# A change to a kernel

A Trainium2 kernel in Tile. Each change is traced through the code before it is run; then its result is given, and at the end why.

## The inputs

From the reference program:

~~~python
D_MODEL = 1024
BATCH = 1
SEQ = 512
DEPTH = 2
CTX_LEN = 256
GRID_W = 64
D_FF = 2816
N_MOD = 9
EPS = 1e-6
ROPE_BASE = 10000.0
Q_BLOCK = 128
MLA_HEADS = 8
MLA_NOPE = 64
MLA_ROPE = 32
MLA_V = 64
MLA_Q_LORA = 384
MLA_KV_LORA = 256
CONV_CH = 512
CONV_WIDTH = 31
HEAD_DIM = 64
GQA_HEADS = 8
GQA_KV_HEADS = 2
NA_HEADS = 8
WIN_H = 8
WIN_W = 16
EVEN_KV_COLS = MLA_KV_LORA + MLA_ROPE
EVEN_CONV_OFF = EVEN_KV_COLS + MLA_Q_LORA
EVEN_COLS = EVEN_CONV_OFF + 2 * CONV_CH
GQA_KV_W = GQA_KV_HEADS * HEAD_DIM
GQA_Q_W = GQA_HEADS * HEAD_DIM
NA_W = NA_HEADS * HEAD_DIM
ODD_KV_COLS = 2 * GQA_KV_W + 2 * NA_W
ODD_COLS = ODD_KV_COLS + GQA_Q_W + NA_W
MIX_OUT = MLA_HEADS * MLA_V + CONV_CH
kernel_name = "hybrid_conv_mla_gqa_natten_dit_block"
_drawn_inputs = setup_inputs
def setup_inputs(seed: int = 0) -> dict:
    key = jax.random.key(seed)
    k_x, k_c, k_ctx, k_cc, k_layers = jax.random.split(key, 5)
    inputs = {
        "x": jax.random.normal(k_x, (BATCH, SEQ, D_MODEL), jnp.float32),
        "c": jax.random.normal(k_c, (BATCH, D_MODEL), jnp.float32),
        "ctx": jax.random.normal(k_ctx, (BATCH, CTX_LEN, D_MODEL), jnp.float32),
        "c_ctx": jax.random.normal(k_cc, (D_MODEL,), jnp.float32),
    }
    layer_keys = jax.random.split(k_layers, DEPTH)
    for i in range(DEPTH):
        inputs.update(_layer_params(layer_keys[i], i))
    return inputs
def setup_inputs(seed=0):
    import zlib
    import numpy as np
    out = dict(_drawn_inputs(seed))
    spreads = {}
    factors = {'ctx': 3.265,
     'l0_mod_b': 3.49,
     'l0_ffn1_norm': 8.0,
     'l0_mix_norm': 8.0,
     'l0_mla_q_norm': 8.0,
     'l0_mla_w_uq': 3.418,
     'l0_mla_kv_norm': 8.0,
     'l0_mla_q_gain': 8.0,
     'l0_mla_k_gain': 8.0,
     'l0_conv_glu_b': 29.136,
     'l0_conv_dw_b': 30.141,
     'l0_conv_ln_g': 41.557,
     'l0_conv_ln_b': 38.529,
     'l0_ffn2_norm': 8.0,
     'l1_mod_b': 4.047,
     'l1_ffn1_norm': 8.0,
     'l1_mix_norm': 8.0,
     'l1_gqa_q_gain': 26.163,
     'l1_gqa_k_gain': 8.0,
     'l1_na_q_gain': 8.0,
     'l1_na_k_gain': 8.0,
     'l1_na_rpb': 57.869,
     'l1_ffn2_norm': 31.92}
    for name, (base, spread) in spreads.items():
        noise = np.random.default_rng([zlib.crc32(name.encode()), seed]).standard_normal(out[name].shape)
        drawn = base * np.exp(spread * noise) if base else spread * noise
        out[name] = __import__('jax').numpy.asarray(drawn.astype(out[name].dtype))
    for name, factor in factors.items():
        out[name] = (out[name] * factor).astype(out[name].dtype)
    return out
~~~

## The kernel

This version passes the check below. Parts that the changes do not touch are left out, as marked.

~~~python
from contextlib import ExitStack
import numpy as np
import concourse.bass as bass
import concourse.tile as tile
from concourse import mybir
F32 = mybir.dt.float32
F32R = mybir.dt.float32r
AF = mybir.ActivationFunctionType
ALU = mybir.AluOpType
AX = mybir.AxisListType
D = 1024
DFF = 2816
NF = DFF // 128
NL = 512
NC = 256
NT = NL + NC
# ... lines 17 to 21 left out
CW = NL + NC + 15
C1 = NL + 15
MLA_SCALE = 96.0 ** -0.5
HD_SCALE = 64.0 ** -0.5
NEG = -1.0e30
LNREG = ((0, 512, 0), (512, 768, C1))
# ... lines 28 to 35 left out
QNP = (0, 0, 0)
Q3 = 0
QN_E = lambda nc: nc.vector
# ... lines 39 to 45 left out
QTV = True
ROPE_E = lambda nc, i: nc.vector
DT = (0, 0, 0, 0, 0, 0, 99, 0)
PT = (0, 0, 0, 0, 0, 0, 99, 0)
TAPT = (0, 2, 4, 5)
PTAPT = (0, 2, 4)
LR, LT, LV = 2, 4, 7
ORD = "SLXTRHMUVB"
HD = 0
NLATE = 3
# ... lines 56 to 61 stand in the diff
BA = 1
SPLIT = (0, 1, 2, 4)
QUART = (2, 4, 6, 7)
QUART6 = (2, 4, 5, 6)
_COLS = {}
def _cols():
    if _COLS:
        return _COLS
    off = 0
    for name, n in (
        ("modb0", 72), ("modb1", 72), ("nrm0", 24), ("nrm1", 24), ("sel", 8), ("sel4", 4),
        ("kvg", 2), ("qg", 3), ("gq96", 1), ("gk96", 1), ("glub", 8), ("dw", 124), ("dwb", 4),
        ("lng", 4), ("lnb", 4), ("gkr", 32), ("gqr", 32), ("cosm", 64), ("sinm", 64),
        ("gqq", 64), ("gqk", 64), ("naq", 64), ("nak", 64), ("cosh", 128), ("sinh", 128),
        ("ident", 128),
# ... lines 77 to 81 left out
class Kern:
    def __init__(self, tc, es, ins, out, dbg=None):
# ... lines 84 to 88 left out
        self.nc = tc.nc
        self.I = ins
        self.out = out
        self.dbg = dbg or {}
        self.uid = 0
        self.pdn = 0
        pool = lambda n, b, **k: es.enter_context(tc.tile_pool(name=n, bufs=b, **k))
        const = pool("const", 1)
        self.wr = pool("wr", 2)
        self.mr = pool("mr", 2)
# ... lines 99 to 106 stand in the diff
        nc = self.nc
        cols = _cols()
        self.sT = const.tile([128, 8, 32], F32, name="sT")
        nc.sync.dma_start(self.sT, ins["cT"])
        nc.scalar.activation(self.sT, self.sT, AF.Silu)
        self.small = const.tile([128, cols["_n"][0]], F32, name="small")
        nc.scalar.dma_start(self.small, ins["small"])
        self.sl = pool("sl", 1)
        self.rb = const.tile([128, NT], F32, name="rb")
# ... lines 116 to 121 stand in the diff
        nc.vector.memset(self.ones, 1.0)
        self.epst = const.tile([128, 1], F32, name="epst")
        nc.vector.memset(self.epst, EPS)
        self.identr = const.tile([128, 128], F32R, name="identr")
        nc.vector.tensor_copy(self.identr, self.col("ident"))
        self.gcomb = const.tile([128, 1], F32, name="gcomb")
        self.nagq = const.tile([128, 64], F32, name="nagq")
        self.evflip = 0
    def col(self, name):
        o, n = _cols()[name]
        return self.small[:, o:o + n]
# ... lines 133 to 135 left out
    def area(self, tag):
        w = AREA_D if tag[0] == "D" else AREA
        return self.sl.tile([128, w], F32, name=self.nm(tag + "_"), tag=tag)
    def rows(self, tags, w, n=8, per=2):
        if isinstance(tags, str):
            tags = [tags + str(i) for i in range(4)]
        ts = [self.area(t) for t in tags[:(n + per - 1) // per]]
        return [ts[i // per][:, (i % per) * w:(i % per + 1) * w] for i in range(n)]
    def t768(self):
        return self.tmp.tile([128, CW + 1], F32, name=self.nm("t"), tag="t")[:, :NT]
    def mt(self):
        return self.mr.tile([128, 1024], F32, name=self.nm("m"), tag="m")
    def stat(self, n):
        if n <= 8:
            return self.sts.tile([128, 8], F32, name=self.nm("sm"), tag="sm")[:, :n]
        return self.st.tile([128, 96], F32, name=self.nm("st"), tag="st")[:, :n]
    def pda(self):
        return self.psa.tile([128, 1024], F32, name=self.nm("pa"), tag="pa")
    def pdb(self):
        return self.psb.tile([128, 1024], F32, name=self.nm("pb"), tag="pb")
    def pd(self):
        self.pdn += 1
        return self.pdb() if self.pdn % 3 == 0 else self.pda()
    def p1(self):
        return self.pss.tile([128, 512], F32, name=self.nm("p1"), tag="p1")
    def mm(self, out, l, r, st, sp):
        self.nc.tensor.matmul(out, l.bitcast(F32R), r.bitcast(F32R), start=st, stop=sp)
    def mmf(self, out, l, r, st, sp):
        self.nc.tensor.matmul(out, l, r, start=st, stop=sp)
    def tt(self, o, a, b, op, e=None):
        (e or self.nc.vector).tensor_tensor(o, a, b, op=op)
    def stt(self, o, a, s, b, op0, op1):
        self.nc.vector.scalar_tensor_tensor(o, a, s, b, op0=op0, op1=op1)
# ... lines 169 to 172 left out
    def unit(self, src, n, pin=lambda i: i, r=None):
        r = self.raw(src, n) if r is None else r
        hi = self.ws.tile([128, 1024], F32R, name=self.nm("wh"), tag="wh")[:, :n]
        lo = self.ws.tile([128, 1024], F32R, name=self.nm("wl"), tag="wl")[:, :n]
        pin(self.nc.scalar.copy(hi, r))
        pin(self.nc.vector.tensor_tensor(lo, r, hi.bitcast(F32), op=ALU.subtract))
        return hi, lo
    def pcopy(self, o, a, s=1.0):
        self.nc.gpsimd.tensor_scalar(o, a, s, 1.0, op0=ALU.mult, op1=ALU.mult)
    def evac(self, o, a):
        self.evflip ^= 1
        if self.evflip:
            self.nc.scalar.copy(o, a)
        else:
            self.nc.vector.tensor_copy(o, a)
    def split(self, hi, lo, src, he="act"):
        hr = hi.bitcast(F32R)
        if he == "act":
            self.nc.scalar.copy(hr, src)
# ... lines 192 to 195 left out
        self.tt(lo.bitcast(F32R), src, hi, ALU.subtract)
    def rstd(self, ss, n, inv_n, mul=None, pin=lambda i: i):
        nc = self.nc
        v = self.stat(n)
        s = self.stat(n)
        r = self.stat(n)
        t = self.stat(n)
        if isinstance(inv_n, float):
            inv_n = [(lambda a: a, inv_n)]
        for sl, iv in inv_n:
            pin(nc.vector.tensor_scalar(sl(v), sl(ss), iv, EPS, op0=ALU.mult, op1=ALU.add))
        pin(nc.scalar.activation(s, v, AF.Sqrt))
        pin(nc.vector.reciprocal(r, s))
        pin(nc.vector.scalar_tensor_tensor(t, r, -0.5, v, op0=ALU.mult, op1=ALU.mult))
        pin(nc.vector.tensor_tensor(t, t, r, op=ALU.mult))
        pin(nc.vector.scalar_tensor_tensor(r, t, 1.5, r, op0=ALU.add, op1=ALU.mult))
        if mul is not None:
            pin(nc.vector.tensor_scalar(r, r, mul, None, op0=ALU.mult))
        return r
    def rb_from_acc(self, inv_n, nt, t0=0):
        for f in self.rb_steps(inv_n, nt, lambda i: i, self.t768, t0):
            f()
    def rb_steps(self, inv_n, nt, pin, buf, t0=0):
# ... lines 219 to 237 left out
        st = [f0, f1]
# ... lines 239 to 270 left out
    def mod_dve(self):
# ... lines 272 to 296 left out
        st = {}
# ... lines 298 to 350 left out
    def prep(self, d, lat_only, pin=None):
        for a, b, v in self.segs(lat_only):
            s = self.am[:, d, v:v + 1]
            if pin:
                hi, x = self.xh[d][:, a:b], self.xv[d][:, a:b]
# ... lines 356 to 360 left out
    def prep_rows(self, lat_only):
        W = 514 if lat_only else 770
        self.xh = self.rows("B", W)
        self.xl = self.rows("C", W)
    def prep_shift(self, L, m, lat_only):
        W = 514 if lat_only else 770
# ... lines 367 to 373 left out
    def ffn(self, win, wout, lat_only, after, mid=None, late=None, fill=(), raws=(), split=None):
        nc = self.nc
        nt = NL if lat_only else NT
        W = nt + 2
# ... lines 378 to 389 left out
        self.slots = 2 * NF + 8 * len(CHUNKS) - 2
        if lat_only:
            v2 = lambda p: p.rearrange("p (b n) -> p b n", b=2)[:, :, :256]
            r2 = lambda p: p[:, :512].rearrange("p (b n) -> p b n", b=2)
        else:
            v2 = lambda p: p[:, :768]
            r2 = lambda p: p
        pt = {}
# ... lines 398 to 506 left out
    def sweep(self, src, off, N, kper, tiles, first=None):
        nd = (len(tiles) + 1) // 2
        pds = [self.pd() for _ in range(nd)]
        pt = [pds[i // 2][:, (i % 2) * 512:(i % 2) * 512 + N] for i in range(len(tiles))]
        kept = []
        def part(k, kn, w, ts_):
            wh, wl = w
            for kk in range(kn):
                ws = slice(kk * N, (kk + 1) * N)
                for t in ts_:
                    ts = slice(t * 128, (t + 1) * 128)
                    for j, (h, w) in enumerate(((self.hh, wh), (self.hl, wh), (self.hh, wl))):
                        self.mm(pt[t], h[k + kk][:, ts], w[:, ws], k + kk == 0 and j == 0, k + kk == 7 and j == 2)
        for k in range(0, 8, kper):
            kn = min(kper, 8 - k)
            kept.append((k, kn, self.unit(src[:, off + k * N:off + (k + kn) * N], kn * N)))
            part(*kept[-1], tiles[:first])
        if first is not None:
            for a in kept:
                part(*a, tiles[first:])
        return pt
    def up_tile(self, ps, hi, lo, t, ws, c0, N):
        n = len(ws)
        ts = slice(t * 128, (t + 1) * 128)
        for k in range(n):
            wh, wl = ws[k]
            for j, (h, w) in enumerate(((hi, wh), (lo, wh), (hi, wl))):
                self.mm(ps[:, :N], h[k][:, ts], w[:, c0:c0 + N], k == 0 and j == 0, k == n - 1 and j == 2)
    def pin(self, ins):
        self.tc.keep_in_program_order(ins)
    def flow(self, items, wo, pre):
        nc = self.nc
        pin = self.pin
        st = {}
# ... lines 541 to 543 left out
        N = len(items)
        for i in range(N + LV):
            for o in ORD:
                if o == "B" and i + BA < N or o == "S" and i == 0:
                    for b in range(0 if o == "S" else i + BA, i + BA + (o == "B")):
# ... lines 549 to 553 left out
                elif o == "T" and LT <= i < N + LT:
                    P, _, m = st[i - LT]
                    pt = self.pdb()
                    for k in range(m // 128):
                        ks = slice(k * 128, (k + 1) * 128)
                        pin(nc.tensor.transpose(pt[:, ks], P[:, ks], self.col("ident")))
                    PT = self.t768()
                    pin(nc.scalar.copy(PT[:, :m], pt[:, :m]))
                    st[i - LT] = PT
                elif o == "R" and LR <= i < N + LR:
                    P, sm, m = st[i - LR]
                    ri = self.stat(1)
                    pin(nc.vector.reciprocal(ri, sm))
                    pin(nc.gpsimd.tensor_scalar(P[:, :m], P[:, :m], ri, 1.0, op0=ALU.mult, op1=ALU.mult))
                elif o == "M" and i < N:
                    if bias[i] is not None:
                        pin(nc.vector.tensor_tensor(ps[:, 0:256], ps[:, 0:256], bias.pop(i), op=ALU.add))
                    nm = self.stat(1)
                    pin(nc.vector.tensor_reduce(nm, ps[:, :n], axis=AX.X, op=ALU.max, negate=True))
                    P = self.t768()
                    sm = self.stat(1)
                    pin(nc.scalar.activation(P[:, :n], ps[:, :n], AF.Exp, bias=nm, accum_out=sm))
                    st[i] = (P, sm, n)
                elif o == "V" and i >= LV:
                    put.append(items[i - LV][2](st.pop(i - LV)))
# ... lines 579 to 587 left out
                elif o == "U" and i in pre:
                    self.pre.append(self.unit(wo[len(self.pre)], 1024, pin))
                elif o == "X" and i < N:
# ... lines 591 to 594 left out
    def pair_values(self, PT, second, col, v0, v1):
        self.PTs.append(PT)
# ... lines 597 to 601 left out
        for kt in range(n):
            for i, v in enumerate((v0[kt], v1[kt])):
                self.pin(self.nc.tensor.matmul(self.po[i * 64:(i + 1) * 64, col:col + 128], v,
# ... lines 605 to 616 left out
        pv = po.rearrange("p (a n) -> p a n", a=n)
        self.pin(self.nc.vector.tensor_copy(ov[r, :, 0, :], pv[0:64]))
        self.pin(self.nc.vector.tensor_copy(ov[r, :, 1, :], pv[64:128]))
    def rope_tables(self, gname, cname, sname, n, h):
        T = self.t768()[:, :4 * n * h].rearrange("p (i t j) -> p i t j", i=4, t=n)
        g = self.col(gname)
        cs = self.col(cname).rearrange("p (t j) -> p t j", t=n)
        sn = self.col(sname).rearrange("p (t j) -> p t j", t=n)
        g1 = g[:, :h].unsqueeze(1).broadcast_to((128, n, h))
        g2 = g[:, h:2 * h].unsqueeze(1).broadcast_to((128, n, h))
# ... lines 627 to 636 stand in the diff
            for k in range(8):
                ks = slice(k * 128, (k + 1) * 128)
                for i, (w, x) in enumerate(((wh, self.hh), (wh, self.hl), (wl, self.hh))):
                    for a, b in ((0, 512), (512, 768)):
                        self.mm(p[:, a:b], w[:, ks], x[k][:, a:b], k == 0 and i == 0, k == 7 and i == 2)
        sg = self.t768()
        gb = self.col("glub")
        nc.scalar.activation(sg, pp[1][:, :768], AF.Sigmoid, bias=gb[:, 4 + c:5 + c])
        yl = self.yb[c][:, 15:527].rearrange("p (r w) -> p w r", r=8)
        self.stt(yl, pp[0][:, 0:512].rearrange("p (w r) -> p w r", r=8), gb[:, c:c + 1],
                 sg[:, 0:512].rearrange("p (w r) -> p w r", r=8), ALU.add, ALU.mult)
        self.stt(self.yb[c][:, 15 + C1:15 + C1 + NC], pp[0][:, 512:768], gb[:, c:c + 1], sg[:, 512:768], ALU.add, ALU.mult)
    def conv_taps(self, c, lo, hi, pool, pin=lambda i: i):
# ... lines 650 to 652 left out
        dw = self.col("dw")[:, c * 31:(c + 1) * 31]
        for w in range(lo, hi):
            yw = y[:, w:w + CW]
            if w == 0:
                pin(nc.scalar.activation(cv, yw, AF.Identity, bias=self.col("dwb")[:, c:c + 1], scale=dw[:, 0:1]))
            elif pool:
                t = self.ctmp or self.mt()[:, :CW]
                pin(nc.gpsimd.tensor_scalar(t, yw, dw[:, w:w + 1], 1.0, op0=ALU.mult, op1=ALU.mult))
                pin(nc.gpsimd.tensor_tensor(cv, cv, t, op=ALU.add))
            else:
                pin(nc.vector.scalar_tensor_tensor(cv, yw, dw[:, w:w + 1], cv, op0=ALU.mult, op1=ALU.add))
    def conv_ln(self):
# ... lines 665 to 667 left out
        def mean(a, b, o):
# ... lines 669 to 671 left out
            def f():
                for c in range(4):
                    y = cv[c][:, o:o + b - a]
                    pin(nc.vector.scalar_tensor_tensor(y, mu, -1.0 / 512, y, op0=ALU.mult, op1=ALU.add))
            return f
        def sq(c):
            t = self.acc if c == 0 else self.mt()
            for a, b, o in LNREG:
                pin(nc.scalar.activation(t[:, a:b], cv[c][:, o:o + b - a], AF.Square))
            if c:
                pin(nc.gpsimd.tensor_tensor(self.acc, self.acc, t[:, :NT], op=ALU.add))
        def scale(c):
# ... lines 684 to 686 left out
        rb = self.rb_steps(1.0 / 512, NT, pin, self.mt)
        mm = lambda i: (rb[i](), rb[i + 1])[1]
        st = [lambda r=r: mean(*r) for r in LNREG]
        st += [lambda c=c: sq(c) for c in range(4)]
        st += [lambda: mm(0), lambda: None, lambda: mm(2), lambda: mm(4)]
        st += [lambda c=c: scale(c) for c in range(4)]
        return st
    def conv_act(self):
        nc = self.nc
        ops = []
        for c0, th, tl in ((0, "E0", "E1"), (2, "D2", "D3")):
            ss = []
            for c in (c0, c0 + 1):
                z = self.cv[c]
                s = self.t768()
                g = self.col("lng")[:, c:c + 1]
                bb = self.col("lnb")[:, c:c + 1]
                nc.scalar.activation(s[:, 0:512].rearrange("p (w r) -> p r w", r=8),
                                     z[:, 0:512].rearrange("p (r w) -> p r w", r=8), AF.Silu, bias=bb, scale=g)
                nc.scalar.activation(s[:, 512:768], z[:, C1:C1 + 256], AF.Silu, bias=bb, scale=g)
                ss.append(s)
            hi = self.rows([th], NT, 2)
            lo = self.rows([tl], NT, 2)
            for i in range(2):
                self.split(hi[i], lo[i], ss[i], CONVHI)
                ops.append((hi[i], lo[i]))
        return ops
    def even_mixer(self):
        nc = self.nc
        self.yb = self.rows(["D0", "D1"], YW, 4)
# ... lines 717 to 729 stand in the diff
            nc.vector.tensor_copy(natA[t], pt[t][:, 0:256])
            nc.vector.tensor_copy(kr[:, t, :], pt[t][:, 256:288])
# ... lines 732 to 741 stand in the diff
        d3 = [(3, w) for w in range(TAPS3, 31)]
        def taps(i):
            for q, n in ((pq, PT[i]), (tq, DT[i])):
# ... lines 745 to 787 stand in the diff
            p = self.pd()
            self.up_tile(p, ckh, ckl, t, wk, 0, 512)
            self.up_tile(p[:, 512:1024], ckh, ckl, t, wk, 512, 512)
            (nc.scalar.copy if EVB[1] else nc.vector.tensor_copy)(K[t][:, :, 0:64], h8(p[:, 0:512]))
            nc.scalar.copy(V[t], p[:, 512:1024])
            sq = self.t768()
            nc.scalar.activation(sq[:, 0:512], p[:, 0:512], AF.Square)
            if i == 0:
                sK = self.stat(16)
            nc.vector.tensor_reduce(sK[:, i * 8:i * 8 + 8], h8(sq[:, 0:512]), axis=AX.X, op=ALU.add)
# ... lines 798 to 818 stand in the diff
            p = (self.p1() if pin == self.pin else self.pdb())[0:96, 0:384]
            nat, hi, lo = (K, kth, ktl) if j < 2 else (Q, qth, qtl)
            t0 = (j % 2) * 3
            cs = slice(t0 * 128, t0 * 128 + 384)
            hi, lo = hi[:, cs], lo[:, cs]
            for t in range(3):
                pin(nc.tensor.transpose(p[:, t * 128:(t + 1) * 128], nat[t0 + t][:, h, :], self.col("ident")))
            g = self.gcomb[0:96, :] if j < 2 else self.ones[0:96, 0:1]
            if HI_ACT:
                pin(nc.scalar.activation(hi.bitcast(F32R), p, AF.Copy, scale=g))
            else:
                pin(nc.vector.tensor_scalar(hi.bitcast(F32R), p, g, None, op0=ALU.mult))
            f = lambda: pin(nc.vector.scalar_tensor_tensor(lo.bitcast(F32R), p, g, hi, op0=ALU.mult, op1=ALU.subtract))
# ... lines 832 to 879 stand in the diff
                if 0 not in orow:
                    orow[0] = self.rows(["E2", "E3"], NT, 4)
                hi, lo = orow[0][j], orow[0][2 + j]
            else:
                hi, lo = self.rows([("D0", "D1")[j - 2]], NT, 2)
            pin(nc.scalar.copy(hi.bitcast(F32R), O[j]))
            pin(nc.vector.tensor_tensor(lo.bitcast(F32R), O[j], hi, op=ALU.subtract))
            return hi, lo
        orow = {}
        def mk(h, t):
            gs, n = (((0, 512, 0), (512, 768, 512)), 768) if t < 4 else (((512, 768, 0),), 256)
            kt0, nk = (0, 6) if t < 4 else (4, 2)
            def S():
                kth, ktl, qth, qtl = (b[0:96, :] for b in bufs[h % 3])
                ts = slice(t * 128, (t + 1) * 128)
                s = self.pda()
                for j, (q, k) in enumerate(((qth, kth), (qtl, kth), (qth, ktl))):
                    for a, b, o in gs:
                        self.pin(nc.tensor.matmul(s[:, o:o + b - a], q[:, ts].bitcast(F32R), k[:, a:b].bitcast(F32R),
                                                  start=j == 0, stop=j == 2))
                return s
            def V_(PT):
                vs = [V[kt0 + kt][:, h * 64:(h + 1) * 64] for kt in range(nk)]
                self.pair_values(PT, t % 2, (t // 2) * 128, vs, vs)
# ... lines 904 to 911 stand in the diff
            if t in PTAPT and p3:
                w3 = p3.pop(0)[1]
                ex.append(lambda: self.conv_taps(3, w3, w3 + 1, True, self.pin))
            if 1 <= t <= 4 and h < 7:
                ex.append(lambda: quarter(h + 1, t - 1))
            if h * 6 + t in OSP:
                ex.append(lambda: done.update({OSP.index(h * 6 + t): osplit(OSP.index(h * 6 + t), self.pin)}))
            if h * 6 + t >= LN0 and ln and not tq and not p3:
# ... lines 920 to 927 stand in the diff
        for f in ln:
            f = f()
            if f:
                f()
        ops = [osplit(j) if j not in done else done[j] for j in range(4)]
        return ops + self.conv_act()
    def rope_q(self, x, T, nh):
        tm = [self.t768()[:, 0:nh * 32].rearrange("p (h j) -> p h j", h=nh) for _ in range(4)]
        x1, x2 = x[:, :, 0:32], x[:, :, 32:64]
        e = (self.nc.vector, self.nc.gpsimd, self.nc.vector, self.nc.gpsimd)
        for i, y in enumerate((x1, x2, x1, x2)):
            self.tt(tm[i], y, T[i].unsqueeze(1).broadcast_to((128, nh, 32)), ALU.mult, e[i])
        self.tt(x1, tm[0], tm[1], ALU.subtract)
        self.tt(x2, tm[2], tm[3], ALU.add, self.nc.gpsimd)
    def head_stats(self, src, dst, sq, nh):
        self.nc.scalar.activation(sq[:, :nh * 64], src, AF.Square)
        self.nc.vector.tensor_reduce(dst, sq[:, :nh * 64].rearrange("p (h e) -> p h e", h=nh), axis=AX.X, op=ALU.add)
    def odd_mixer(self):
        nc = self.nc
        A0, A1, D2, D3, E2, E3 = (self.area(n) for n in ("A0", "A1", "D2", "D3", "E2", "E3"))
        h8 = lambda a: a.rearrange("p (h e) -> p h e", h=8)
        cq = [h8(A0[:, 512 * t:512 * (t + 1)]) for t in range(3)] + [h8(A1[:, 0:512])]
        ck = A1[:, 512:1280].rearrange("p (t h e) -> p t h e", t=6, h=2)
        nkr = [self.area(n)[:, 0:1536] for n in ("A2", "A3")]
        nk = [h8(a[:, 512 * t:512 * (t + 1)]) for a in nkr for t in range(3)]
        nqr = [D2[:, 0:1536], D3[:, 0:512]]
        nv = self.rows(["D0", "D1"], 512, 6, 3)
        nq = [h8(D2[:, 512 * t:512 * (t + 1)]) for t in range(3)] + [h8(D3[:, 0:512])]
        cv = D3[:, 512:1280].rearrange("p (t n) -> p t n", t=6)
        bias = self.rows(["E0", "E1"], 384, 8, 4)
        v64 = E2[:, 0:1536].rearrange("p (t n) -> p t n", t=3)
        mask = E3[:, 0:1024].rearrange("p (b y) -> p b y", b=4)
        nc.scalar.dma_start(mask, self.I["mask"].rearrange("p (b y) -> p b y", b=4))
        for h in range(8):
            nc.scalar.dma_start(bias[h], self.I["rpbT"][:, h * 384:(h + 1) * 384])
        W = self.I["wodd"]
        hv = lambda a, n: a.rearrange("p (h e) -> p h e", h=n)
        pt = self.sweep(W, 0, 512, 2, range(4))
        sq_ = self.stat(32)
        for t in range(4):
            nc.vector.tensor_copy(cq[t], hv(pt[t], 8))
            self.head_stats(pt[t], sq_[:, t * 8:(t + 1) * 8], self.t768(), 8)
        pt = self.sweep(W, 4096, 256, 4, range(6))
        sk_ = self.stat(12)
        for t in range(6):
            nc.vector.tensor_copy(ck[:, t], hv(pt[t][:, 0:128], 2))
            nc.scalar.copy(cv[:, t], pt[t][:, 128:256])
            self.head_stats(pt[t][:, 0:128], sk_[:, t * 2:(t + 1) * 2], self.t768(), 2)
        rq = self.rstd(sq_, 32, 1.0 / 64, HD_SCALE)
        rk = self.rstd(sk_, 12, 1.0 / 64)
        T = self.rope_tables("gqk", "cosh", "sinh", 4, 32)
        self.tt(ck, ck, rk.rearrange("p (t h) -> p t h", t=6).unsqueeze(3).broadcast_to((128, 6, 2, 64)), ALU.mult)
        for t in range(4):
            self.rope_q(ck[:, t], [T[:, i, t, :] for i in range(4)], 2)
        self.tt(ck[:, 4:6], ck[:, 4:6], self.col("gqk").unsqueeze(1).unsqueeze(1).broadcast_to((128, 2, 2, 64)), ALU.mult)
        T = self.rope_tables("gqq", "cosh", "sinh", 4, 32)
        for t in range(4):
            self.tt(cq[t], cq[t], rq[:, t * 8:(t + 1) * 8].unsqueeze(2).broadcast_to((128, 8, 64)), ALU.mult)
            self.rope_q(cq[t], [T[:, i, t, :] for i in range(4)], 8)
        self.tt(self.nagq, self.col("naq"), self.col("nak"), ALU.mult)
        pt = self.sweep(W, 6144, 512, 2, range(6))
        snk = self.stat(48)
        for t in range(6):
            nc.vector.tensor_copy(nk[t], hv(pt[t], 8))
            self.head_stats(pt[t], snk[:, t * 8:(t + 1) * 8], self.t768(), 8)
        rnk = self.rstd(snk, 48, 1.0 / 64)
        for t in range(6):
            self.tt(nk[t], nk[t], rnk[:, t * 8:(t + 1) * 8].unsqueeze(2).broadcast_to((128, 8, 64)), ALU.mult, NKE(nc))
            self.tt(nk[t], nk[t], self.nagq.unsqueeze(1).broadcast_to((128, 8, 64)), ALU.mult, NKE(nc))
        pt = self.sweep(W, 10240, 512, 2, range(6))
        for t in range(6):
            self.evac(nv[t], pt[t])
# ... lines 1000 to 1004 left out
        for g in range(2):
            kd.append([self.t768() for _ in range(2)])
            kdv = [k.rearrange("p (t r e) -> p t r e", t=6, r=2) for k in kd[g]]
            src = ck[:, :, g, :].unsqueeze(2).broadcast_to((128, 6, 2, 64))
            nc.scalar.copy(kdv[0].bitcast(F32R), src)
            self.tt(kdv[1].bitcast(F32R), src, kdv[0], ALU.subtract)
        gk = {}
        def gq_split(h, pin):
            gk[h] = self.ws.tile([128, 1024], F32R, name=self.nm("wh"), tag="wh")[:, 0:512]
            pv = gk[h].rearrange("p (t s e) -> p t s e", t=4, s=2)
            hs = slice(h * 64, (h + 1) * 64)
            xs = ((slice(0, 3), A0[:, 0:1536].rearrange("p (t n) -> p t n", t=3)[:, :, hs]), (slice(3, 4), A1[:, 0:512].rearrange("p (t n) -> p t n", t=1)[:, :, hs]))
            for ts, x in xs:
                pin(nc.gpsimd.tensor_scalar(pv[:, ts, 0, :], x, 1.0, 1.0, op0=ALU.mult, op1=ALU.mult))
            def f():
                for ts, x in xs:
                    pin(nc.vector.tensor_tensor(pv[:, ts, 1, :], x, pv[:, ts, 0, :].bitcast(F32), op=ALU.subtract))
            return f
        def gq_T(h, pin):
            p = self.p1()
            for t in range(4):
                pin(nc.tensor.transpose(p[:, t * 128:(t + 1) * 128].bitcast(F32R), gk[h][:, t * 128:(t + 1) * 128], self.identr))
            return lambda: pin((nc.vector.tensor_copy if QTV else nc.scalar.copy)(QT[h % 2].bitcast(F32R), p))
        for h in range(2):
            gq_split(h, plain)()
        pt = self.sweep(W, 14336, 512, 2, range(4))
        snq = self.stat(32)
        for t in range(4):
            nc.vector.tensor_copy(nq[t], hv(pt[t], 8))
            self.head_stats(pt[t], snq[:, t * 8:(t + 1) * 8], self.t768(), 8)
# ... lines 1035 to 1048 left out
        B2, C1, C2 = (self.area(n) for n in ("B2", "C1", "C2"))
# ... lines 1050 to 1052 left out
        B3, C3 = self.area("B3"), self.area("C3")
# ... lines 1054 to 1057 left out
        def na_split(h, j):
            if j == 0:
                pk[h] = [self.mr.tile([128, 1024], F32, name=self.nm("m"), tag="m") for _ in range(2)]
            kp, qp = pk[h]
            hs = slice(h * 64, (h + 1) * 64)
            if j < 2:
                kv = kp[:, j * 384:(j + 1) * 384].rearrange("p (t s e) -> p t s e", t=3, s=2)
                x = nkr[j][:, :, hs]
                hi, lo = kv[:, :, 0, :], kv[:, :, 1, :]
            else:
# ... lines 1068 to 1071 left out
                hi, lo = qv[:, 0, ts], qv[:, 1, ts]
# ... lines 1073 to 1075 left out
        def na_quarter(h, j):
            kp, qp = pk[h]
# ... lines 1078 to 1100 left out
        def mkn(h, b):
# ... lines 1102 to 1114 left out
            def B():
                tm = self.tmq.tile([128, 256], F32, name=self.nm("tm"), tag="tm")
# ... lines 1117 to 1125 left out
        def osplit(j, pin=plain):
            if j not in done:
# ... lines 1128 to 1131 left out
                hi, lo = orow[n // 3][n % 3], orow[n // 3][3 + n % 3]
# ... lines 1133 to 1141 left out
        def add(it, ex):
# ... lines 1143 to 1146 left out
        for h in range(8):
# ... lines 1148 to 1151 left out
            for i, q in enumerate(seq):
# ... lines 1153 to 1155 left out
                ex = []
# ... lines 1157 to 1195 left out
    def build(self):
        nc = self.nc
        I = self.I
# ... lines 1199 to 1202 left out
        for _ in range(8):
# ... lines 1204 to 1292 left out
def _rope(dim):
# ... lines 1294 to 1297 left out
    col = (t % 64).astype(np.float32)
# ... lines 1299 to 1303 left out
def _rpb_table(rpb):
    H = rpb.shape[0]
    T = np.zeros((128, H, 48, 8), rpb.dtype)
# ... lines 1307 to 1312 left out
def _mask():
    m = np.full((128, 4, 32, 8), NEG, np.float32)
    st = (0, 8, 24, 32)
    for b in range(4):
        for c in range(16):
            col = 16 * b + c
# ... lines 1319 to 1417 left out
~~~

## The check

Each version is built for the chip and then run in the instruction-level simulator with its race detector on. The run must end, and the outputs must be finite and agree with the reference within bounds. A version can fail by a data race, a semaphore race, a deadlock, NaN or inf, wrong values, a read of memory that it has not written, or a refusal by the build. The simulator fills memory that was never written with NaN and refuses most reads of bytes that still belong to an earlier tile. Tile gives a tile its slot at its first write; tiles of one tag take their slots in the order in which the code first writes them, while other ready work may be reordered; a deadlock over slots is found when the kernel is built. The race detector takes semaphore waits and drains, with what follows from them, as order. Queue order serves between TensorE's matmuls and transposes, except in the row-tile case below; on another engine it does not order a compute instruction's write after an earlier compute instruction's read, whatever the distance. It also counts as data races, when nothing orders them, two engines on one PSUM bank and 32-partition quadrant, reads included; two matmuls from different row tiles of one tiling mode into one bank and quadrant; and two Pool instructions in which different Q7 cores both read or both write the same 16 partitions, the cores being counted from each operand's start partition. A wait on an engine's compute instruction covers its earlier compute instructions. Most reads of SBUF or PSUM bytes last written under another tensor's name are refused, padding included.

## Change 1, to the kernel above

~~~diff
--- before.py
+++ after.py
@@ -56,6 +56,7 @@
 D0 = 4
 RBD = 5
 RBW = 1
+CST = ("", "", "KC", "0", "1", "23", "45", "A")
 EVB = (0, 1)
 NQA = ()
 RAWD = (0, 5)
@@ -99,8 +100,8 @@
         self.ws = pool("ws", 3)
         self.tmp = pool("tmp", 8)
         self.tmq = pool("tmq", 3)
-        self.st = pool("st", 8)
-        self.sts = pool("sts", 24)
+        self.st = pool("st", 7)
+        self.sts = pool("sts", 18)
         self.psa = pool("psa", 2, space=bass.MemoryType.PSUM)
         self.psb = pool("psb", 1, space=bass.MemoryType.PSUM)
         self.pss = pool("pss", 2, space=bass.MemoryType.PSUM)
@@ -116,6 +117,7 @@
         self.acc = const.tile([128, NT], F32, name="acc")
         self.mod = [const.tile([128, 72, 2], F32, name=f"mod{i}") for i in range(2)]
         self.xs4 = const.tile([128, 32], F32, name="xs4")
+        self.kr = const.tile([128, 192], F32, name="kr")
         self.am = const.tile([128, 8, 2], F32, name="am")
         self.hg = const.tile([128, 8, 2], F32, name="hg")
         self.ones = const.tile([128, 128], F32, name="ones")
@@ -627,10 +629,12 @@
         for i, (a, b) in enumerate(((g1, cs), (g2, sn), (g1, sn), (g2, cs))):
             self.tt(T[:, i, :, :], b, a, ALU.mult)
         return T
-    def conv_unit(self, c):
+    def conv_unit(self, c, steps):
         nc = self.nc
         pp = []
         for gu in range(2):
+            for f in steps[gu]:
+                f()
             wh, wl = self.unit(self.I["wconv"][c * 2 + gu], 1024)
             p = self.pd()
             pp.append(p)
@@ -717,13 +721,16 @@
         self.cv = self.rows(["D2", "D3"], CW, 4)
         E0, E1, E2 = (self.area(n) for n in ("E0", "E1", "E2"))
         natB = [E0[:, 384 * t:384 * (t + 1)] for t in range(4)] + [E1[:, 384 * t:384 * (t + 1)] for t in range(2)]
-        natA = [E1[:, 768 + 256 * t:1024 + 256 * t] for t in range(3)] + [E2[:, 256 * t:256 * (t + 1)] for t in range(3)]
-        kr = E2[:, 768:960].rearrange("p (t n) -> p t n", t=6)
-        self.ctmp = self.area("A3")[:, :CW]
+        natA = [E2[:, 256 * t:256 * (t + 1)] for t in range(6)]
+        kr = self.kr.rearrange("p (t n) -> p t n", t=6)
+        self.ctmp = None
         for c in range(4):
             for a, b in ((0, 15), (527, 542), (YW - 15, YW)):
                 nc.vector.memset(self.yb[c][:, a:b], 0.0)
         self.tt(self.gcomb[:, :], self.col("gq96"), self.col("gk96"), ALU.mult)
+        h8 = lambda a: a.rearrange("p (h e) -> p h e", h=8)
+        hv = lambda a: a.rearrange("p (h e) -> p h e", e=96)
+        v2 = lambda a, i: a.rearrange("p (t i) -> p t i", i=2)[:, :, i]
         pt = self.sweep(self.I["wA"], 0, 288, 3, range(6), 4)
         sA = self.stat(12)
         for t in range(6):
@@ -732,10 +739,90 @@
             junk = self.t768()
             nc.scalar.activation(junk[:, :256], pt[t][:, 0:256], AF.Square, accum_out=sA[:, 2 * t:2 * t + 1])
             nc.scalar.activation(junk[:, 256:288], pt[t][:, 256:288], AF.Square, accum_out=sA[:, 2 * t + 1:2 * t + 2])
-        v2 = lambda a, i: a.rearrange("p (t i) -> p t i", i=2)[:, :, i]
         rA = self.rstd(sA, 12, [(lambda a: v2(a, 0), 1.0 / 256), (lambda a: v2(a, 1), 1.0 / 32)])
         for t in range(6):
             self.pcopy(natA[t], natA[t], rA[:, 2 * t:2 * t + 1])
+        self.tt(kr, kr, v2(rA, 1).unsqueeze(2).broadcast_to((128, 6, 32)), ALU.mult)
+        pt = self.sweep(self.I["wB"], 0, 384, 2, range(6))
+        sB = self.stat(6)
+        for t in range(6):
+            (nc.scalar.copy if EVB[0] else nc.vector.tensor_copy)(natB[t], pt[t])
+            junk = self.t768()
+            nc.scalar.activation(junk[:, :384], pt[t], AF.Square, accum_out=sB[:, t:t + 1])
+        rB = self.rstd(sB, 6, 1.0 / 384)
+        for t in range(6):
+            nc.scalar.activation(natB[t], natB[t], AF.Copy, scale=rB[:, t:t + 1])
+        def lora_t(nat, hi, lo, k, gn):
+            p = self.pd()
+            for t in range(6):
+                nc.tensor.transpose(p[:, t * 128:(t + 1) * 128], nat[t][:, k * 128:(k + 1) * 128], self.col("ident"))
+            g = self.col(gn)[:, k:k + 1]
+            nc.scalar.activation(hi[k].bitcast(F32R), p[:, :768], AF.Copy, scale=g)
+            self.stt(lo[k].bitcast(F32R), p[:, :768], g, hi[k], ALU.mult, ALU.subtract)
+        def rope(x, T, u, nh):
+            tm = [self.t768()[:, 0:nh * 64].rearrange("p (t h s j) -> p t h s j", t=2, h=nh, s=2) for _ in range(2)]
+            for i in range(2):
+                for s_ in range(2):
+                    self.tt(tm[i][:, :, :, s_, :], x[:, :, :, s_ * 16:s_ * 16 + 16],
+                            T[:, 2 * i + s_, 2 * u:2 * u + 2, :].unsqueeze(2).broadcast_to((128, 2, nh, 16)), ALU.mult)
+            self.tt(x[:, :, :, 0:16], tm[0][:, :, :, 0, :], tm[0][:, :, :, 1, :], ALU.subtract)
+            self.tt(x[:, :, :, 16:32], tm[1][:, :, :, 0, :], tm[1][:, :, :, 1, :], ALU.add)
+        def krope():
+            gk = self.col("gkr")
+            self.tt(kr[:, 4:6, :], kr[:, 4:6, :], gk.unsqueeze(1).broadcast_to((128, 2, 32)), ALU.mult)
+            T = self.rope_tables("gkr", "cosm", "sinm", 4, 16)
+            tm = [self.t768()[:, 0:64].rearrange("p (t j) -> p t j", t=4) for _ in range(4)]
+            x1, x2 = kr[:, 0:4, 0:16], kr[:, 0:4, 16:32]
+            for i, x in enumerate((x1, x2, x1, x2)):
+                self.tt(tm[i], x, T[:, i, :, :], ALU.mult)
+            self.tt(x1, tm[0], tm[1], ALU.subtract)
+            self.tt(x2, tm[2], tm[3], ALU.add)
+        cq6 = self.rows(["A0", "A1", "A2"], NT, 6)
+        cqh, cql = cq6[:3], cq6[3:]
+        gq = self.col("gqr")
+        qs = {}
+        def q_tile(t):
+            u, i = t // 2, t % 2
+            if t == 0:
+                qs["a"] = [self.area(n)[:, 0:1536] for n in ("E0", "E1", "A3")]
+                qs["w"] = [self.unit(self.I["wuq"][k], 768) for k in range(3)]
+                qs["T"] = self.rope_tables("gqr", "cosm", "sinm", 4, 16)
+            T = qs["T"]
+            qp = qs["a"][u].rearrange("p (t h e) -> p t h e", t=2, e=96)
+            qn, qr = qp[:, :, :, 0:64], qp[:, :, :, 64:96]
+            if i == 0:
+                qs["s"] = self.stat(32)
+            sQ = qs["s"]
+            p = self.pd()
+            self.up_tile(p, cqh, cql, t, qs["w"], 0, 512)
+            self.up_tile(p[:, 512:768], cqh, cql, t, qs["w"], 512, 256)
+            nc.scalar.copy(qp[:, i, :, 0:64], h8(p[:, 0:512]))
+            nc.scalar.copy(qp[:, i, :, 64:96], h8(p[:, 512:768]))
+            sq = self.t768()
+            nc.scalar.activation(sq, p[:, 0:768], AF.Square)
+            nc.vector.tensor_reduce(sQ[:, i * 8:i * 8 + 8], h8(sq[:, 0:512]), axis=AX.X, op=ALU.add)
+            nc.vector.tensor_reduce(sQ[:, 16 + i * 8:24 + i * 8], h8(sq[:, 512:768]), axis=AX.X, op=ALU.add)
+            if i == 0:
+                return
+            rQ = self.rstd(sQ, 32, [(lambda a: a[:, 0:16], 1.0 / 64), (lambda a: a[:, 16:32], 1.0 / 32)], MLA_SCALE)
+            rv = lambda a, n: a.rearrange("p (t h) -> p t h", t=2).unsqueeze(3).broadcast_to((128, 2, 8, n))
+            self.tt(qr, qr, rv(rQ[:, 16:32], 32), ALU.mult)
+            if u == 2:
+                self.tt(qr, qr, gq.unsqueeze(1).unsqueeze(1).broadcast_to((128, 2, 8, 32)), ALU.mult)
+            else:
+                rope(qr, T, u, 8)
+            self.tt(qn, qn, rv(rQ[:, 0:16], 64), ALU.mult)
+        ck4 = []
+        def ck_t():
+            ck4.extend(self.rows(["E3", "A0"], NT, 4))
+            for k in range(2):
+                lora_t(natA, ck4[:2], ck4[2:], k, "kvg")
+        def cq_t():
+            for k in range(3):
+                lora_t(natB, cqh, cql, k, "qg")
+        steps = {"K": krope, "C": cq_t, "A": ck_t}
+        for t in range(6):
+            steps[str(t)] = lambda t=t: q_tile(t)
         tq = [(c, w) for c in (0, 2) for w in range(31)]
         pq = [(1, w) for w in range(31)] + [(3, w) for w in range(TAPS3E)]
         p3 = [(3, w) for w in range(TAPS3E, TAPS3)]
@@ -745,43 +832,15 @@
                 for c, w in q[:n]:
                     self.conv_taps(c, w, w + 1, q is pq)
                 del q[:n]
-        self.conv_unit(0)
-        self.conv_unit(1)
-        taps(0)
-        self.conv_unit(2)
-        taps(1)
-        self.conv_unit(3)
-        taps(2)
-        pt = self.sweep(self.I["wB"], 0, 384, 2, range(6))
-        sB = self.stat(6)
-        for t in range(6):
-            (nc.scalar.copy if EVB[0] else nc.vector.tensor_copy)(natB[t], pt[t])
-            junk = self.t768()
-            nc.scalar.activation(junk[:, :384], pt[t], AF.Square, accum_out=sB[:, t:t + 1])
-        rB = self.rstd(sB, 6, 1.0 / 384)
-        for t in range(6):
-            nc.scalar.activation(natB[t], natB[t], AF.Copy, scale=rB[:, t:t + 1])
-        taps(3)
-        taps(4)
-        cq6 = self.rows("B", NT, 6)
-        ck4 = self.rows(["B3", "C3"], NT, 4)
+        for c in range(4):
+            self.conv_unit(c, [[steps[x] for x in CST[2 * c + g]] for g in range(2)])
+            taps(c)
         ckh, ckl = ck4[:2], ck4[2:]
-        cqh, cql = cq6[:3], cq6[3:]
-        def lora_t(nat, hi, lo, n, gn):
-            for k in range(n):
-                p = self.pd()
-                for t in range(6):
-                    nc.tensor.transpose(p[:, t * 128:(t + 1) * 128], nat[t][:, k * 128:(k + 1) * 128], self.col("ident"))
-                g = self.col(gn)[:, k:k + 1]
-                nc.scalar.activation(hi[k].bitcast(F32R), p[:, :768], AF.Copy, scale=g)
-                self.stt(lo[k].bitcast(F32R), p[:, :768], g, hi[k], ALU.mult, ALU.subtract)
-        lora_t(natA, ckh, ckl, 2, "kvg")
-        hv = lambda a: a.rearrange("p (h e) -> p h e", e=96)
-        Ka = [self.area(n)[:, 0:1536] for n in ("A0", "A1", "A2")]
+        Ka = [self.area(n)[:, 0:1536] for n in ("A1", "A2", "C2")]
         K = [hv(a[:, i * 768:(i + 1) * 768]) for a in Ka for i in range(2)]
+        Q = [hv(a[:, i * 768:(i + 1) * 768]) for a in qs["a"] for i in range(2)]
         V = self.rows("C", 512, 6, 3)
         wk = [self.unit(self.I["wukv"][k], 1024) for k in range(2)]
-        h8 = lambda a: a.rearrange("p (h e) -> p h e", h=8)
         Kp = [a.rearrange("p (t h e) -> p t h e", t=2, e=96) for a in Ka]
         for t in range(6):
             i = t % 2
@@ -798,21 +857,9 @@
             if i:
                 rK = self.rstd(sK, 16, 1.0 / 64)
                 kn = Kp[t // 2][:, :, :, 0:64]
-                self.tt(kn, kn, rK.rearrange("p (t h) -> p t h", t=2).unsqueeze(3).broadcast_to((128, 2, 8, 64)), ALU.mult, QN_E(nc))
-        lora_t(natB, cqh, cql, 3, "qg")
-        taps(5)
-        self.tt(kr, kr, v2(rA, 1).unsqueeze(2).broadcast_to((128, 6, 32)), ALU.mult)
-        gk = self.col("gkr")
-        self.tt(kr[:, 4:6, :], kr[:, 4:6, :], gk.unsqueeze(1).broadcast_to((128, 2, 32)), ALU.mult)
-        T = self.rope_tables("gkr", "cosm", "sinm", 4, 16)
-        tm = [self.t768()[:, 0:64].rearrange("p (t j) -> p t j", t=4) for _ in range(4)]
-        x1, x2 = kr[:, 0:4, 0:16], kr[:, 0:4, 16:32]
-        for i, x in enumerate((x1, x2, x1, x2)):
-            self.tt(tm[i], x, T[:, i, :, :], ALU.mult)
-        self.tt(x1, tm[0], tm[1], ALU.subtract)
-        self.tt(x2, tm[2], tm[3], ALU.add)
-        for t in range(6):
+                self.tt(kn, kn, rK.rearrange("p (t h) -> p t h", t=2).unsqueeze(3).broadcast_to((128, 2, 8, 64)), ALU.mult)
             self.evac(K[t][:, :, 64:96], kr[:, t, :].unsqueeze(1).broadcast_to((128, 8, 32)))
+        taps(4)
         bufs = [self.rows(["B3", "C3"], NT, 4)]
         def quarter(h, j, pin=self.pin):
             kth, ktl, qth, qtl = (b[0:96, :] for b in bufs[h % 3])
@@ -832,48 +879,13 @@
             if pin == self.pin and LO_LATER:
                 return f
             f()
-        Qa = [self.area(n)[:, 0:1536] for n in ("E0", "E1", "C2")]
-        Q = [hv(a[:, i * 768:(i + 1) * 768]) for a in Qa for i in range(2)]
-        for j in range(2):
+        for j in (2, 3, 0, 1):
             quarter(0, j, lambda i: i)
-        ws = [self.unit(self.I["wuq"][k], 768) for k in range(3)]
-        T = self.rope_tables("gqr", "cosm", "sinm", 4, 16)
-        gq = self.col("gqr")
-        for u in range(3):
-            qp = Qa[u].rearrange("p (t h e) -> p t h e", t=2, e=96)
-            qn, qr = qp[:, :, :, 0:64], qp[:, :, :, 64:96]
-            sQ = self.stat(32)
-            for i in range(2):
-                t = u * 2 + i
-                p = self.pda()
-                self.up_tile(p, cqh, cql, t, ws, 0, 512)
-                self.up_tile(p[:, 512:768], cqh, cql, t, ws, 512, 256)
-                nc.scalar.copy(Q[t][:, :, 0:64], h8(p[:, 0:512]))
-                nc.scalar.copy(Q[t][:, :, 64:96], h8(p[:, 512:768]))
-                sq = self.t768()
-                nc.scalar.activation(sq, p[:, 0:768], AF.Square)
-                nc.vector.tensor_reduce(sQ[:, i * 8:i * 8 + 8], h8(sq[:, 0:512]), axis=AX.X, op=ALU.add)
-                nc.vector.tensor_reduce(sQ[:, 16 + i * 8:24 + i * 8], h8(sq[:, 512:768]), axis=AX.X, op=ALU.add)
-            rQ = self.rstd(sQ, 32, [(lambda a: a[:, 0:16], 1.0 / 64), (lambda a: a[:, 16:32], 1.0 / 32)], MLA_SCALE)
-            rv = lambda a, n: a.rearrange("p (t h) -> p t h", t=2).unsqueeze(3).broadcast_to((128, 2, 8, n))
-            self.tt(qr, qr, rv(rQ[:, 16:32], 32), ALU.mult)
-            if u == 2:
-                self.tt(qr, qr, gq.unsqueeze(1).unsqueeze(1).broadcast_to((128, 2, 8, 32)), ALU.mult)
-                self.tt(qn, qn, rv(rQ[:, 0:16], 64), ALU.mult, nc.gpsimd if QNP[u] else None)
-                continue
-            tm = [self.t768()[:, 0:512].rearrange("p (t h s j) -> p t h s j", t=2, h=8, s=2) for _ in range(2)]
-            for i in range(2):
-                for s_ in range(2):
-                    self.tt(tm[i][:, :, :, s_, :], qr[:, :, :, s_ * 16:s_ * 16 + 16],
-                            T[:, 2 * i + s_, 2 * u:2 * u + 2, :].unsqueeze(2).broadcast_to((128, 2, 8, 16)), ALU.mult, ROPE_E(nc, i))
-            self.tt(qr[:, :, :, 0:16], tm[0][:, :, :, 0, :], tm[0][:, :, :, 1, :], ALU.subtract)
-            self.tt(qr[:, :, :, 16:32], tm[1][:, :, :, 0, :], tm[1][:, :, :, 1, :], ALU.add)
-            self.tt(qn, qn, rv(rQ[:, 0:16], 64), ALU.mult, nc.gpsimd if QNP[u] else None)
         taps(6)
         tq += d3
         self.ctmp = None
         ln = self.conv_ln()
-        O = self.rows(["B2", "A3"], NT, 4)
+        O = self.rows(["B2", "A0"], NT, 4)
         done = {}
         def osplit(j, pin=lambda i: i):
             if j < 2:
@@ -904,8 +916,6 @@
                 if t == 5:
                     return self.put_heads(O[h // 2], h, 0, 384, True)
             ex = []
-            if Q3 and h == 0 and t == 0:
-                ex.append(lambda: quarter(0, 3))
             if t in TAPT and tq and (tq[0][0] != 3 or not p3):
                 c, w = tq.pop(0)
                 ex.append(lambda: self.conv_taps(c, w, w + 1, False, self.pin))
@@ -920,8 +930,6 @@
                 ex.append(ln.pop(0))
             return S, n, V_, ex
         bufs += [self.rows(t, NT, 4) for t in (["B0", "B1"], ["E2", "E3"])]
-        for j in range(2, 3 if Q3 else 4):
-            quarter(0, j, lambda i: i)
         self.flow([mk(h, t) for h in range(8) for t in range(6)], self.I["wo0"], PRE)
         for c, w in tq:
             self.conv_taps(c, w, w + 1, False)
~~~

### Trace

1. The hunks, in order.
 - `CST` is a new constant with eight strings, one per (c, gu) of the conv units.
 - Pool `st` goes from 8 to 7 slots and pool `sts` from 24 to 18.
 - `self.kr`, [128, 192] F32, is added to `const`.
 - `conv_unit(c, steps)` runs `steps[gu]` before each `unit` and `pd`.
 - In `even_mixer`, `natA` moves wholly to E2, `kr` moves to the const tile, and `ctmp` becomes None.
 - The wB sweep moves up. `krope`, `cq_t`, `q_tile` and `ck_t` become closures. `cq6` goes to A0–A2, the Q areas to E0, E1, A3, and `ck4` to E3, A0.
 - The conv loop calls these closures, with taps after each unit. `Ka` becomes A1, A2, C2.
 - The old Q code goes, the quarters of head 0 run as 2, 3, 0, 1, and `O` becomes B2, A0.
 - The `Q3` branches and the late quarters are removed.

2. `kr` and space. `kr` is 6 × 32 = 192 floats, which is 768 bytes. The pools give back one 96-float slot (384 bytes) and six 8-float slots (192 bytes). Growth is 192 bytes and the total cannot be formed from the printed lines. `nc.vector.tensor_copy(kr[:, t, :], ...)` writes all six rows under that name before the `tt(kr, kr, ...)` scaling. This closes.

3. Can `st` with 7 slots run dry? `rstd` makes four tiles beside its input, so `sQ` plus v, s, r, t is 5. In the odd mixer `sq_`, `sk_` and four tiles make 6. Next, `rq`, `sk_` and four more also make 6. Both fit in 7. The `flow` stats are `nm`, `sm`, `ri` over a lag of `LR = 2`, a handful against 18. This closes on the printed lines.

4. Is an area overwritten while still to be read?
 - `natB` in the old E0 and E1 is last read by `cq_t` in `"KC"`. The new E0 is first written by `q_tile(0)`, one step later.
 - `cq6` row 0 in A0 is last read by `q_tile(5)` in `"45"`. The new A0 of `ck4` is written in `"A"`, after it.
 - A1 and A2 for `Ka` also follow `q_tile(5)`. C2 follows the last conv unit, where `hl` is last read if it lies in C, as `prep_rows` suggests.
 - `O` in A0 comes after the K loop, which reads `ck4`. A3 holds Q through the flow and nothing else now claims it.
 - E2 and E3 for `bufs` follow `ck_t` and the K loop respectively.
 The area order is sound.

5. `ctmp = None` sends Pool taps to `self.mt()[:, :CW]`. CW = 512 + 256 + 15 = 783 fits in 1024 columns. Each `t` is written by the multiply and read by the following add, so a slot of `mr` is freed at once. This closes.

6. PSUM tiles held in `conv_unit`. `pp[0]` is held across `steps[1]`, until the `stt` that follows `pp[1]`. Let r be `pdn` at entry, which the left-out lines decide. The sweeps of wA and wB take 3 each, leaving the residue at r. Counting from there:
 - c=0: `pp` are r+1, r+2.
 - c=1: `cq_t` takes r+3..r+5, `pp[0]` r+6, `q_tile(0)` r+7, `pp[1]` r+8.
 - c=2: `q_tile(1)` r+9, `pp[0]` r+10, `q_tile(2)` r+11, `q_tile(3)` r+12, `pp[1]` r+13.
 - c=3: `q_tile(4)` r+14, `q_tile(5)` r+15, `pp[0]` r+16, `ck_t` r+17, r+18, `pp[1]` r+19.
 With r ≡ 2 mod 3, r+10 and r+13 would both fall on the single `pb` slot while `pp[0]` is unread. With r ≡ 0 or 1 the tiles fit, as slots come from a free pool. This stays open because r is unseen.

7. Weight slots. `self.ws = pool("ws", 3)` gives tags `wh` and `wl` three slots each, and every `unit` takes one of each. `q_tile(0)` runs `qs["w"] = [self.unit(self.I["wuq"][k], 768) for k in range(3)]`, which takes three. These are read by `self.up_tile(p, cqh, cql, t, qs["w"], 0, 512)` for every t from 0 to 5. Their last reader is therefore `q_tile(5)`, in `"45"` at c=3.
 The old code made the three units and ran all six tiles with no other `unit` between. What does the new code put between?

8. By hand through the loop.
 - c=1, gu=0: `"KC"` makes no unit. `self.unit(self.I["wconv"][2], 1024)` takes one slot, released after its 48 matmuls.
 - c=1, gu=1: `"0"` calls `q_tile(0)`. Three wuq units are first written; once earlier units are released, `wh` is 3 of 3 and `wl` is 3 of 3.
 - Still c=1, gu=1: `wh, wl = self.unit(self.I["wconv"][3], 1024)` asks for a fourth. `nc.scalar.copy(hi, r)` needs a `wh` slot, and none is freed until `q_tile(5)` has read.

9. Could the scheduler break this by running `q_tile(1)` to `q_tile(5)` ahead of the conv unit? Their weights and `cqh`, `cql` do not depend on it. The PSUM tags do bind them. `pp[1]` at r+8 is first written by matmuls that need the blocked `wh`, and tiles of one tag are first written in code order.
 - r ≡ 0: tag `pb` gets r+9, r+12, r+15. Tag `pa` gets r+8, r+10, r+11, so `q_tile(2)` at r+11 waits behind r+8.
 - r ≡ 1: r+8 and r+11 are both on `pb`, so `q_tile(2)` waits behind r+8.
 - r ≡ 2: r+8 and r+9 are both on `pa`, so `q_tile(1)` already waits behind r+8.
 In each case some `q_tile` before the fifth cannot write its PSUM tile, and it holds readers of all three wuq units. Those units are then never released, so the conv unit never gets a slot. The cycle closes for every r.

10. Might a unit live elsewhere? `unit` is printed in full: both tiles come from `self.ws` with tags `"wh"` and `"wl"`. A 768-column unit is a slice of a [128, 1024] tile and holds a whole slot. The `raw` staging in another pool does not matter.

11. Remaining places. `qs["T"]` holds one `t` slot of 8 from `q_tile(0)` to `q_tile(3)`. Beside it stand `sq`, two `tm` and `sg`, which is at most 5. The quarters of head 0 read Q and K only after both are filled. `sB`, `rB` and the `natB` scaling keep their order. The new elementwise operands are SBUF or PSUM on ScalarE and VectorE, at most one PSUM input each. No further fault appears.

12. Weighing. The weight-slot cycle of steps 7 to 9 holds on every schedule that the rules allow and is met when the kernel is built, before any value exists. The PSUM cycle of step 6 depends on an unseen count and would end the same way. The forecast is a slot deadlock found at build, first at the second unit of `conv_unit(1)`.

Verdict before the run: it deadlocks (chance of passing: 4 in 100).

### Result

The version deadlocked.

~~~text
DeadlockException: Deadlock detected!
Tile C2_777_6400 (needed by I-6534, InstTensorCopy from kernel.py::187) is waiting for a slot of tag 'C2' of pool 'sl' (bufs=1); all of that tag's slots are held by C2_589_5048.
Tile A1_775_6398 (needed by I-6434, InstTensorCopy from kernel.py::187) is waiting for a slot of tag 'A1' of pool 'sl' (bufs=1); all of that tag's slots are held by A1_681_5639.
Tile A2_776_6399 (needed by I-6484, InstTensorCopy from kernel.py::187) is waiting for a slot of tag 'A2' of pool 'sl' (bufs=1); all of that tag's slots are held by A2_682_5640.
Tile wh721_5907 (needed by I-5909, InstTensorCopy from kernel.py::179) is waiting for a slot of tag 'wh' of pool 'ws' (bufs=3); all of that tag's slots are held by wh708_5858, wh711_5864, wh714_5870.
Tile pb725_5964 (needed by I-5965, InstMatmult from kernel.py::164) is waiting for a slot of tag 'pb' of pool 'psb' (bufs=1); all of that tag's slots are held by pb703_5804.
Tile r748_6139 (needed by I-6140, InstDMACopy from kernel.py::173) is waiting for a slot of tag 'r' of pool 'wr' (bufs=2); all of that tag's slots are held by r720_5905, r733_6011.
If the tiles on a line above must be live at the same time, raise bufs= for their tag or give some of them another tag.
  line 1421, in kernel: build(nc, arrays)
  line 1413, in build: with tile.TileContext(nc) as tc:
~~~

## Trying a fix

Steps 7 to 9 found it: wh708, wh711 and wh714 are the three wuq units, wh721 is the unit of wconv[3]. pb703 is its pp[0] and pb725 the tile of q_tile(1), so r ≡ 0. Reloading wuq at each step string frees the slots.

~~~diff
--- before.py
+++ after.py
@@ -786,6 +786,7 @@
             if t == 0:
                 qs["a"] = [self.area(n)[:, 0:1536] for n in ("E0", "E1", "A3")]
+                qs["T"] = self.rope_tables("gqr", "cosm", "sinm", 4, 16)
+            if any(s[:1] == str(t) for s in CST):
                 qs["w"] = [self.unit(self.I["wuq"][k], 768) for k in range(3)]
-                qs["T"] = self.rope_tables("gqr", "cosm", "sinm", 4, 16)
             T = qs["T"]
             qp = qs["a"][u].rearrange("p (t h e) -> p t h e", t=2, e=96)
~~~

The units are now made at t = 0, 1, 2 and 4, and each set has its last reader before the next conv unit, so three slots suffice. The tiles and their order in PSUM stay as they were; with r ≡ 0 step 6 finds room. No memory is added. What remains is a fault hidden by the deadlock: a live range in left-out lines. Nine more units only add copies. Chance of passing: 85 in 100.

The patched version passed the check.

The run confirms that reloading the wuq units removes the cycle and that nothing behind it fails the check; the patched version was not run on a chip. The patch cures the fault and keeps the interleaving of `CST`. It gives up reuse of one weight set. "Nine more units only add copies" is short: each also stages its rows and runs a `tensor_tensor` subtract. A fourth `ws` slot would be another place, if space allows.

## Why change 1 failed

The rule comes from the code and the message: a slot of tag `wh` or `wl` is freed only after the last reader of its tile, so units that stay live plus the unit being made must fit in the `bufs` of `ws`. Before the change the three wuq units could fill the pool safely, because all six Q tiles read them before any other `unit` was called.

On a chip. The build stops while the instructions are being ordered, so no program exists and nothing reaches a chip.

The trace in hindsight. The forecast was right, and steps 7 to 9 decided it. Step 6 left r open. The message settles it: counting names, the holder of `pb` is the first `pp` tile of `conv_unit(1)`, at r+6, so r ≡ 0 mod 3 and step 6's separate PSUM cycle was absent. For that residue `q_tile(1)` at r+9 already stops behind r+6, earlier than the `q_tile(2)` that step 9 followed; both waits hold. Step 4 guessed where `hl` lies. The patched version takes its PSUM tiles in the same order, and with r ≡ 0 they fit as step 6 said. With r ≡ 2, step 6's PSUM cycle would have remained after this patch.

To carry over. When work that keeps weight tiles live across several steps is interleaved with other users of the same tag, count the live tiles against `bufs` at each interleaving point, and check whether the later readers can run ahead or are stopped by a PSUM tile that the blocked user holds.
